# A change to a kernel

A Trainium2 kernel in Tile. Each change is traced through the code before it is run; then its result is given, and at the end why.

## The inputs

From the reference program:

~~~python
D_MODEL = 2048
BATCH = 1
SEQ = 256
DEPTH = 1
N_META = 16
CHUNK = 64
MIX_WIDTH = D_MODEL
GLA_WIDTH = MIX_WIDTH // 2
POOL_WIDTH = MIX_WIDTH - GLA_WIDTH
GLA_HEADS = 4
GLA_DV = GLA_WIDTH // GLA_HEADS
GLA_DK = GLA_DV // 2
GLA_KW = GLA_HEADS * GLA_DK
GATE_RANK = 16
GATE_TAU = 16.0
POOL_WINDOWS = (2, 4, 8, 16)
POOL_GROUPS = len(POOL_WINDOWS)
POOL_GC = POOL_WIDTH // POOL_GROUPS
D_FF = 4 * D_MODEL
EPS = 1e-6
SPLIT_POINTS = (
    GLA_KW,
    2 * GLA_KW,
    2 * GLA_KW + GLA_WIDTH,
    2 * GLA_KW + 2 * GLA_WIDTH,
    2 * GLA_KW + 2 * GLA_WIDTH + GATE_RANK,
)
D_IN = 2 * GLA_KW + 2 * GLA_WIDTH + GATE_RANK + POOL_WIDTH
kernel_name = "hybrid_gla_multiscale_pool_meta"
_drawn_inputs = setup_inputs
def setup_inputs(seed: int = 0) -> dict:
    key = jax.random.key(seed)
    ks = jax.random.split(key, 16)
    f32 = jnp.float32
    nrm = lambda k, shape, s: jax.random.normal(k, shape, f32) * s
    return {
        "x": nrm(ks[0], (BATCH, SEQ, D_MODEL), 1.0),
        "meta_tokens": nrm(ks[1], (N_META, D_MODEL), 1.0),
        "norm1_w": 1.0 + nrm(ks[2], (DEPTH, D_MODEL), 0.02),
        "w_in": nrm(ks[3], (DEPTH, D_MODEL, D_IN), D_MODEL ** -0.5),
        "gate_w2": nrm(ks[4], (DEPTH, GATE_RANK, GLA_KW), GATE_RANK ** -0.5),
        "gate_b": nrm(ks[5], (DEPTH, GLA_KW), 0.1),
        "gla_norm_w": 1.0 + nrm(ks[6], (DEPTH, GLA_DV), 0.02),
        "pool_w": nrm(ks[7], (DEPTH, POOL_GROUPS, POOL_GC, POOL_GC), POOL_GC ** -0.5),
        "pool_scale": 1.0 + nrm(ks[8], (DEPTH, POOL_WIDTH), 0.1),
        "w_out": nrm(ks[9], (DEPTH, MIX_WIDTH, D_MODEL), MIX_WIDTH ** -0.5),
        "norm2_w": 1.0 + nrm(ks[10], (DEPTH, D_MODEL), 0.02),
        "mlp_w1": nrm(ks[11], (DEPTH, D_MODEL, D_FF), D_MODEL ** -0.5),
        "mlp_w2": nrm(ks[12], (DEPTH, D_FF, D_MODEL), D_FF ** -0.5),
        "final_norm_w": 1.0 + nrm(ks[13], (D_MODEL,), 0.02),
    }
def setup_inputs(seed=0):
    import zlib
    import numpy as np
    out = dict(_drawn_inputs(seed))
    spreads = {}
    factors = {'norm1_w': 3.012,
     'gate_b': 3.486,
     'gla_norm_w': 20.308,
     'norm2_w': 10.806,
     'final_norm_w': 21.343,
     'pool_scale': 3.202}
    for name, (base, spread) in spreads.items():
        noise = np.random.default_rng([zlib.crc32(name.encode()), seed]).standard_normal(out[name].shape)
        drawn = base * np.exp(spread * noise) if base else spread * noise
        out[name] = __import__('jax').numpy.asarray(drawn.astype(out[name].dtype))
    for name, factor in factors.items():
        out[name] = (out[name] * factor).astype(out[name].dtype)
    return out
~~~

## The kernel

This version passes the check below.

~~~python
from contextlib import ExitStack
import concourse.bass as bass
import concourse.tile as tile
from concourse import mybir
from concourse._compat import with_exitstack
F32 = mybir.dt.float32
F32R = mybir.dt.float32r
I32 = mybir.dt.int32
AF = mybir.ActivationFunctionType
ALU = mybir.AluOpType
PSUM = bass.MemoryType.PSUM
P = 128
D = 2048
KD = D // P
S = 256
NT = S // P
META = 16
L = META + S
H = 4
DK = 128
DV = 256
RANK = 16
FF = 4 * D
GROUPS = 8
EPS = 1e-6
MAGIC = 0x5F3759DF
C_TRI, C_AFH, C_AFT, C_AFM, C_ID, C_ONE, C_MASK = 0, 128, 192, 320, 416, 544, 672
N_TRI, N_CONST = 416, 800
REP = 6
@with_exitstack
def hybrid_gla_pool_kernel(
    ctx: ExitStack,
    tc: tile.TileContext,
    wts: bass.AP,
    xT: bass.AP,
    x: bass.AP,
    meta: bass.AP,
    w_glr: bass.AP,
    gate_w2: bass.AP,
    rows: bass.AP,
    cols: bass.AP,
    pool_w: bass.AP,
    const: bass.AP,
    out: bass.AP,
):
    nc = tc.nc
    act, dve, pe = nc.scalar, nc.vector, nc.tensor
    cp = ctx.enter_context(tc.tile_pool(name="cp", bufs=1))
    mp = ctx.enter_context(tc.tile_pool(name="mp", bufs=4))
    rawp = ctx.enter_context(tc.tile_pool(name="rawp", bufs=4))
    hip = ctx.enter_context(tc.tile_pool(name="hip", bufs=4))
    lop = ctx.enter_context(tc.tile_pool(name="lop", bufs=4))
    banks = ctx.enter_context(ExitStack())
    accp = banks.enter_context(tc.tile_pool(name="accp", bufs=4, space=PSUM))
    gpp = banks.enter_context(tc.tile_pool(name="gpp", bufs=4, space=PSUM))
    gstack = ctx.enter_context(ExitStack())
    big = gstack.enter_context(tc.tile_pool(name="big", bufs=1))
    gt = gstack.enter_context(tc.tile_pool(name="gt", bufs=4))
    gq = gstack.enter_context(tc.tile_pool(name="gq", bufs=1))
    def acc():
        return accp.tile([P, 512], F32, tag="acc", name="acc")
    def gp():
        return gpp.tile([P, 512], F32, tag="gp", name="gp")
    def split(raw, hi, lo):
        act.copy(out=hi, in_=raw)
        last_lo[:] = [dve.tensor_tensor(out=lo, in0=raw, in1=hi.bitcast(F32), op=ALU.subtract)]
    last_lo = []
    side = []
    def idle():
        pass
    riders = []
    def run_side():
        while side:
            f = side.pop(0)
            f()
            if f not in riders:
                break
    def raw_chunk(ci, parts=1):
        raw = rawp.tile([P, 2048], F32, tag="raw", name="raw")
        n = 2048 // parts
        for i in range(parts):
            nc.sync.dma_start(out=raw[:, i * n : (i + 1) * n], in_=wts[ci, :, i * n : (i + 1) * n])
        return raw
    def halves(raw):
        res = []
        for hf in range(2):
            hi = hip.tile([P, 1024], F32R, tag="hi", name="hi")
            lo = lop.tile([P, 1024], F32R, tag="lo", name="lo")
            split(raw[:, hf * 1024 : (hf + 1) * 1024], hi, lo)
            res.append((hi, lo))
        return res
    cst = cp.tile([P, N_CONST], F32, name="cst")
    ident = cst[:, C_ID : C_ID + P]
    col = cp.tile([P, 24], F32, name="col")
    n2, psc = col[:, 0:16], col[:, 16:24]
    one = cp.tile([P, 1], F32, name="one")
    dve.memset(one, 1.0)
    warm = cp.tile([P, 512], mybir.dt.bfloat16, name="warm")
    dve.memset(warm, 1.0)
    ps = gp()
    for _ in range(9):
        pe.matmul(ps, warm[:, :P], warm, start=True, stop=True)
    u_hi = big.tile([P, KD, L], F32R, tag="u_hi", name="u_hi")
    u_lo = big.tile([P, KD, L], F32R, tag="u_lo", name="u_lo")
    def load_x(k0, n, eng=nc.sync):
        st = mp.tile([P, 4, L + 1], F32, tag="m", name="xTs")
        eng.dma_start(out=st[:, :n], in_=xT[:, k0 : k0 + n, :])
        return st
    x_first = [load_x(k, 1, act) for k in range(2)]
    warm = cp.tile([P, 1], F32, name="warm1")
    act.activation(warm, one, AF.Exp)
    def make_u(k, st):
        w = st[:, L : L + 1]
        act.activation(u_hi[:, k, :], st[:, :L], AF.Copy, scale=w)
        dve.scalar_tensor_tensor(
            out=u_lo[:, k, :], in0=st[:, :L], scalar=w,
            in1=u_hi[:, k, :].bitcast(F32), op0=ALU.mult, op1=ALU.subtract,
        )
    early = gq.tile([P, 768], F32, tag="gw0", name="early")
    glr_raw, gb = early[:, 512:], early[:, :512]
    g2 = gq.tile([96, 512], F32, tag="gw1", name="g2")
    g2r = gq.tile([96, 512], F32R, name="g2r")
    gnw = gq.tile([P, DV], F32, name="gnw")
    def rsqrt(dst, ssq, n, parts, w):
        v = cp.tile([P, w], F32, tag="rs_v", name="rs_v", bufs=2)[:parts]
        a = cp.tile([P, w], F32, tag="rs_a", name="rs_a", bufs=2)[:parts]
        dve.tensor_scalar(out=v, in0=ssq, scalar1=1.0 / n, scalar2=EPS, op0=ALU.mult, op1=ALU.add)
        dve.tensor_scalar(
            out=dst.bitcast(I32), in0=v.bitcast(I32), scalar1=-0.5, scalar2=float(MAGIC),
            op0=ALU.mult, op1=ALU.add,
        )
        for _ in range(3):
            dve.tensor_tensor(out=a, in0=v, in1=dst, op=ALU.mult)
            dve.scalar_tensor_tensor(out=a, in0=a, scalar=-0.5, in1=dst, op0=ALU.mult, op1=ALU.mult)
            dve.scalar_tensor_tensor(out=dst, in0=a, scalar=1.5, in1=dst, op0=ALU.add, op1=ALU.mult)
    ssq1 = cp.tile([P, 3], F32, name="ssq1")
    dve.memset(ssq1, 1.0)
    rstd = cp.tile([P, 3], F32, name="rstd")
    rbc = cp.tile([P, L], F32, name="rbc")
    xn = {}
    def rms1_load(t):
        xn[t] = mp.tile([P, D], F32, tag="m", name="xn")
        nc.sync.dma_start(out=xn[t] if t < 2 else xn[t][:META], in_=x[:, t, :] if t < 2 else meta)
    def rms1_sum(t):
        v = xn[t] if t < 2 else xn[t][:META]
        act.activation(v, v, AF.Square, accum_out=ssq1[: P if t < 2 else META, t : t + 1])
    def rms1_end():
        rsqrt(rstd, ssq1, D, P, 3)
    def rms1_rows():
        ps = gp()
        for t in range(3):
            n = P if t < 2 else META
            o = META + t * P if t < 2 else 0
            dg = gt.tile([P, P], F32, tag="sm", name="dg")
            dve.tensor_scalar(
                out=dg[:n, :n], in0=ident[:n, :n], scalar1=rstd[:n, t : t + 1], scalar2=None, op0=ALU.mult
            )
            pe.matmul(ps[:, o : o + n], cst[:n, C_ONE : C_ONE + P], dg[:n, :n], start=True, stop=True)
        dve.tensor_copy(out=rbc, in_=ps[:, :L])
    def ws_strip(raws, lo_t, side=None):
        n = L - lo_t
        ps = [acc(), acc()]
        for c, raw in enumerate(raws):
            if callable(raw):
                raw = raw()
            for hf, (hi, lo) in enumerate(halves(raw)):
                for j in range(4):
                    k = c * 8 + hf * 4 + j
                    for m in range(2):
                        o = ps[m][:, :n]
                        cs = slice(j * 256 + m * P, j * 256 + (m + 1) * P)
                        pe.matmul(o, hi[:, cs], u_hi[:, k, lo_t:L], start=k == 0, stop=False)
                        pe.matmul(o, hi[:, cs], u_lo[:, k, lo_t:L], start=False, stop=False)
                        pe.matmul(o, lo[:, cs], u_hi[:, k, lo_t:L], start=False, stop=k == KD - 1)
                run_side()
        return [p[:, :n] for p in ps]
    def as_chunk(ps, ci, a_hi, a_lo, off, ks, k0, first, last):
        hs = halves(raw_chunk(ci))
        for j in range(4):
            hi, lo = hs[j // 2]
            cs = slice((j % 2) * 512, (j % 2 + 1) * 512)
            k = k0 + j
            for t in range(NT):
                ts = slice(off + t * P, off + (t + 1) * P)
                st, sp = first and j == 0, last and j == 3
                pe.matmul(ps[t], a_hi[:, k, ts], hi[:, cs], start=st, stop=False)
                pe.matmul(ps[t], a_hi[:, k, ts], lo[:, cs], start=False, stop=False)
                pe.matmul(ps[t], a_lo[:, k, ts], hi[:, cs], start=False, stop=sp)
            if j % 2:
                run_side()
    kp = [acc() for _ in range(H)]
    for c in range(4):
        raw = rawp.tile([P, 2048], F32, tag="raw", name="raw")
        xs = {}
        if c == 0:
            steps = ((0, 1), (1, 1), (2, 2))
        else:
            steps = ((0, 4),)
        for o, n in steps:
            st = x_first[o] if c == 0 and o < 2 else load_x(4 * c + o, n)
            for j in range(n):
                xs[o + j] = st[:, j]
            nc.sync.dma_start(
                out=raw[:, o * 512 : (o + n) * 512], in_=wts[c, :, o * 512 : (o + n) * 512]
            )
        w = []
        for hf in range(2):
            hi = hip.tile([P, 1024], F32R, tag="hi", name="hi")
            lo = lop.tile([P, 1024], F32R, tag="lo", name="lo")
            for j in (2 * hf, 2 * hf + 1):
                make_u(4 * c + j, xs[j])
                cs = slice((j % 2) * 512, (j % 2 + 1) * 512)
                split(raw[:, j * 512 : (j + 1) * 512], hi[:, cs], lo[:, cs])
            w.append((hi, lo))
        for jj in ((0,), (1,), (2, 3)) if c == 0 else ((0, 1), (2, 3)) if c < 3 else ((0, 1, 2, 3),):
            for m in range(H):
                for j in jj:
                    k = 4 * c + j
                    hi, lo = w[j // 2]
                    o = kp[m][:, :L]
                    cs = slice((j % 2) * 512 + m * P, (j % 2) * 512 + (m + 1) * P)
                    pe.matmul(o, hi[:, cs], u_hi[:, k, :], start=k == 0, stop=False)
                    pe.matmul(o, hi[:, cs], u_lo[:, k, :], start=False, stop=False)
                    pe.matmul(o, lo[:, cs], u_hi[:, k, :], start=False, stop=k == KD - 1)
    ci = 4
    nc.sync.dma_start(out=glr_raw, in_=w_glr)
    nc.sync.dma_start(out=cst, in_=const)
    nc.sync.dma_start(out=col, in_=cols)
    nc.sync.dma_start(out=g2, in_=gate_w2)
    nc.sync.dma_start(out=gb, in_=rows[:, 0:512].partition_broadcast(P))
    nc.sync.dma_start(out=gnw, in_=rows[:, 512:768].partition_broadcast(P))
    kT = [gq.tile([P, L], F32, name=f"kT{h}") for h in range(H)]
    for m in range(H):
        if m % 2:
            dve.tensor_copy(out=kT[m], in_=kp[m][:, :L])
        else:
            act.copy(out=kT[m], in_=kp[m][:, :L])
    def norm_k():
        for m in range(H):
            dve.tensor_tensor(out=kT[m], in0=kT[m], in1=rbc, op=ALU.mult)
            dve.tensor_tensor(out=kT[m][:, :META], in0=kT[m][:, :META], in1=rbc[:, :META], op=ALU.mult)
    def norm_k_late():
        rms1_rows()
        norm_k()
    cr = gq.tile([P, N_TRI], F32R, name="cr")
    act.copy(out=cr, in_=cst[:, :N_TRI])
    for t in range(3):
        side.append(lambda t=t: rms1_sum(t))
    side += [idle, rms1_end, idle, idle, norm_k_late]
    def first_loads():
        for t in range(3):
            rms1_load(t)
    side[:0] = [idle, idle, first_loads]
    def ws_next(lo_t=0):
        nonlocal ci
        a, b = ci, ci + 1
        ci += 2
        return ws_strip([lambda: raw_chunk(a), lambda: raw_chunk(b)], lo_t)
    gl = gq.tile([P, KD, 96], F32R, tag="vn2", name="gl")
    glr_v = glr_raw.rearrange("p (k c) -> p k c", c=RANK)
    for r in range(0, 96, 32):
        act.copy(out=gl[:, :, r : r + 16], in_=glr_v)
        dve.tensor_tensor(
            out=gl[:, :, r + 16 : r + 32], in0=glr_v, in1=gl[:, :, r : r + 16].bitcast(F32), op=ALU.subtract
        )
    act.copy(out=g2r, in_=g2)
    dve.tensor_tensor(out=g2r[32:64], in0=g2[32:64], in1=g2r[32:64].bitcast(F32), op=ALU.subtract)
    ps = acc()
    for k in range(KD):
        pe.matmul(ps[:96, :L], gl[:, k, :], u_hi[:, k, :], start=k == 0, stop=False)
        pe.matmul(ps[:96, :L], gl[:, k, :], u_lo[:, k, :], start=False, stop=k == KD - 1)
    glrT = gq.tile([96, L], F32R, name="glrT")
    act.copy(out=glrT, in_=ps[:96, :L])
    dve.tensor_tensor(out=glrT[64:96], in0=ps[64:96, :L], in1=glrT[64:96].bitcast(F32), op=ALU.subtract)
    lgs = []
    def log_gates():
        g, lg, l_hi, l_lo = (mp.tile([P, 3, 512], d, tag="m", name="lg") for d in (F32, F32, F32R, F32R))
        lgs.extend((l_hi, l_lo, g, lg))
        dve.memset(g[:, 2], 0.0)
        for t in (2, 0, 1):
            n = P if t < 2 else META
            o = META + t * P if t < 2 else 0
            ps = gp()
            pe.matmul(ps[:n], glrT[:, o : o + n], g2r, start=True, stop=True)
            dve.scalar_tensor_tensor(
                out=g[:n, t], in0=ps[:n], scalar=rstd[:n, t : t + 1], in1=gb[:n], op0=ALU.mult, op1=ALU.add
            )
        act.activation(lg, g, AF.Abs)
        act.activation(lg, lg, AF.Exp, scale=-1.0)
        act.activation(lg, lg, AF.Ln, bias=1.0)
    def log_gates_end():
        l_hi, l_lo, g, lg = lgs
        dve.scalar_tensor_tensor(out=lg, in0=g, scalar=0.0, in1=lg, op0=ALU.min, op1=ALU.subtract)
        split(lg, l_hi, l_lo)
    eG = [gq.tile([P, S], F32, name=f"eG{h}") for h in range(H)]
    kk = [gq.tile([P, 2, 3, 64], F32, name=f"kk{h}") for h in range(H)]
    RM = REP * META
    ke = [gq.tile([P, RM + P], F32, name=f"ke{h}") for h in range(H)]
    dtot = gq.tile([P, H], F32, name="dtot")
    def gates(h, t):
        hs = slice(h * DK, (h + 1) * DK)
        ps = gp()
        if t < 2:
            n = 320 if t == 0 else 192
            r = cr[:, C_TRI : C_TRI + n]
            for i in range(2):
                pe.matmul(ps[:, :n], lgs[i][:, t, hs], r, start=i == 0, stop=i == 1)
            ts = slice(t * P, (t + 1) * P)
            act.activation(eG[h][:, ts], ps[:, 0:128], AF.Exp)
            act.activation(
                kk[h][:, t, 0::2], ps[:, 0:128].rearrange("p (c b) -> p c b", c=2), AF.Exp, scale=-1.0
            )
            act.activation(kk[h][:, t, 1], ps[:, 128:192], AF.Exp)
            if t == 0:
                act.activation(ke[h][:, RM:], ps[:, 192:320], AF.Exp)
        else:
            r = cr[:META, C_AFM : C_AFM + RM]
            for i in range(2):
                pe.matmul(ps[:, :RM], lgs[i][:META, 2, hs], r, start=i == 0, stop=i == 1)
            act.activation(ke[h][:, :RM], ps[:, :RM], AF.Exp)
            kv = kT[h][:, META:].rearrange("p (t c b) -> p t c b", t=2, c=2)
            km = ke[h][:, :RM].rearrange("p (r c) -> p r c", c=META)
            kr = kT[h][:, :META].unsqueeze(1).to_broadcast([P, REP, META])
            dve.tensor_tensor(out=km, in0=kr, in1=km, op=ALU.mult)
            dve.tensor_tensor(out=ke[h][:, RM:], in0=kT[h][:, META : META + P], in1=ke[h][:, RM:], op=ALU.mult)
            for c, k0 in ((0, 0), (1, 0), (2, 1)):
                dve.tensor_tensor(out=kk[h][:, :, c], in0=kv[:, :, k0], in1=kk[h][:, :, c], op=ALU.mult)
            dve.tensor_tensor(
                out=dtot[:, h : h + 1], in0=eG[h][:, 63:64], in1=eG[h][:, 127:128], op=ALU.mult
            )
    side += [log_gates, idle, idle, log_gates_end, idle]
    for h in range(H):
        for t in range(2):
            side.append(lambda h=h, t=t: [gates(h, i) for i in ((0,), (1, 2))[t]])
    vn = [gq.tile([P, H * DV], F32, tag=f"vn{t}", name=f"vn{t}") for t in range(2)]
    vm = gq.tile([RM, H * DV], F32R, tag="vn2", name="vm")
    def values(i, p):
        vT = gt.tile([P, 512 + 2 * RM], F32, tag="tmp", name="vT")
        for m in range(2):
            dve.tensor_copy(out=vT[:, m * S : (m + 1) * S], in_=p[m][:, META:])
            o = 512 + m * RM
            dve.tensor_copy(
                out=vT[:, o : o + RM].rearrange("p (r c) -> p r c", c=META),
                in_=p[m][:, :META].unsqueeze(1).to_broadcast([P, REP, META]),
            )
        def back():
            vs = slice(i * 256, (i + 1) * 256)
            for t in range(2):
                ps = gp()
                for m in range(2):
                    o = m * S + t * P
                    pe.transpose(ps[:, m * P : (m + 1) * P], vT[:, o : o + P], ident)
                act.activation(vn[t][:, vs], ps[:, :256], AF.Copy, scale=rstd[:, t : t + 1])
            ps = gp()
            for m in range(2):
                o = 512 + m * RM
                pe.transpose(ps[:RM, m * P : (m + 1) * P], vT[:, o : o + RM], ident)
            act.activation(vm[:, vs], ps[:RM, :256], AF.Copy, scale=0.5)
            dve.scalar_tensor_tensor(
                out=vm[32:64, vs], in0=ps[32:64, :256], scalar=0.5,
                in1=vm[32:64, vs].bitcast(F32), op0=ALU.mult, op1=ALU.subtract,
            )
        riders.append(back)
        side.insert(side.index(norm_k_late) + 1 if norm_k_late in side else 0, back)
    for i in range(4):
        values(i, ws_next())
    qd = [gq.tile([P, S], F32, name=f"qd{h}") for h in range(H)]
    qi = [gq.tile([P, 3 * P], F32, name=f"qi{h}") for h in range(H)]
    far_sc = mp.tile([P, H, S], F32R, tag="m", name="far_sc")
    sm = [far_sc[:RM, h, :S] for h in range(H)]
    sx = [kT[h][:, META : META + P] for h in range(H)]
    sc = [gq.tile([P, S], F32, name=f"sc{h}") for h in range(H)]
    gw = [gq.tile([P, H * DV], F32, tag=f"gw{t}", name=f"gw{t}") for t in range(2)]
    ssqo = cp.tile([P, 2 * H], F32, name="ssqo")
    rso = cp.tile([P, 2 * H], F32, name="rso")
    def evac_q(h, p):
        dve.tensor_tensor(out=qd[h], in0=p, in1=rbc[:, META:], op=ALU.mult)
        dve.scalar_tensor_tensor(
            out=qd[h], in0=qd[h], scalar=float(DK) ** -0.5, in1=eG[h], op0=ALU.mult, op1=ALU.mult
        )
        qv = qd[h].rearrange("p (t c) -> p t c", t=2)
        iv = qi[h].rearrange("p (t c) -> p t c", t=3)[:, 0::2]
        act.copy(out=iv[:, :, :64], in_=qv[:, :, :64])
        for t in range(2):
            dve.tensor_scalar(
                out=iv[:, t, 64:], in0=qv[:, t, 64:], scalar1=eG[h][:, t * P + 63 : t * P + 64],
                scalar2=None, op0=ALU.mult,
            )
        dve.tensor_scalar(
            out=qi[h][:, P : 2 * P], in0=qi[h][:, 2 * P :], scalar1=dtot[:, h : h + 1], scalar2=None, op0=ALU.mult
        )
    def far(h):
        ps = gp()
        pe.matmul(ps[:RM, :S], ke[h][:, :RM], qi[h][:, :S], start=True, stop=True)
        pe.matmul(ps[:, S : S + P], ke[h][:, RM:], qi[h][:, 2 * P :], start=True, stop=True)
        act.copy(out=sm[h], in_=ps[:RM, :S])
        dve.tensor_tensor(
            out=sm[h][64:], in0=ps[64:RM, :S], in1=sm[h][64:].bitcast(F32), op=ALU.subtract
        )
        act.copy(out=sx[h], in_=ps[:, S : S + P])
    def scores(h):
        ps = gp()
        dve.memset(sc[h], 0.0)
        kf = kk[h].rearrange("p t c b -> p t (c b)")
        for t in range(2):
            for c in range(2):
                cs = slice(t * P + c * 64, t * P + (c + 1) * 64)
                pe.matmul(ps[:, cs], kf[:, t, 64 * c : 64 * c + P], qd[h][:, cs], start=True, stop=True)
        for t in range(2):
            ts = slice(t * P, (t + 1) * P)
            dve.copy_predicated(
                out=sc[h][:, ts], mask=cst[:, C_MASK : C_MASK + P].bitcast(I32), data=ps[:, ts]
            )
    def output(h, t):
        vs = slice(h * DV, (h + 1) * DV)
        ts = slice(t * P, (t + 1) * P)
        ps = gp()
        pe.matmul(ps[:, :DV], sm[h][:, ts], vm[:, vs], start=True, stop=False)
        if t:
            pe.matmul(ps[:, :DV], sx[h], vn[0][:, vs], start=False, stop=False)
        pe.matmul(ps[:, :DV], sc[h][:, ts], vn[t][:, vs], start=False, stop=True)
        i = t * H + h
        junk = gt.tile([P, 544], F32, tag="tmp", name="junk")[:, :DV]
        act.activation(junk, ps[:, :DV], AF.Square, accum_out=ssqo[:, i : i + 1])
        dve.tensor_tensor(out=gw[t][:, vs], in0=ps[:, :DV], in1=gw[t][:, vs], op=ALU.mult)
    def evac_r(s, ps):
        for t in range(2):
            g = gw[t][:, s * 512 : (s + 1) * 512]
            act.activation(g, ps[t], AF.Silu, scale=rstd[:, t : t + 1])
            for h in range(2):
                dve.tensor_tensor(
                    out=g[:, h * DV : (h + 1) * DV], in0=g[:, h * DV : (h + 1) * DV], in1=gnw, op=ALU.mult
                )
    for i in range(2):
        p = ws_next(META)
        for m in range(2):
            evac_q(2 * i + m, p[m])
            side.append(lambda h=2 * i + m: far(h))
            side.append(lambda h=2 * i + m: scores(h))
    def evac_hl(hi, lo, ps):
        act.copy(out=hi, in_=ps)
        dve.tensor_tensor(out=lo, in0=ps, in1=hi.bitcast(F32), op=ALU.subtract)
    for s in range(2):
        rp = [acc(), acc()]
        for c in range(4):
            as_chunk(rp, ci, u_hi, u_lo, META, 4, 4 * c, c == 0, c == 3)
            ci += 1
        evac_r(s, rp)
        for h in (2 * s, 2 * s + 1):
            for t in range(2):
                side.append(lambda h=h, t=t: output(h, t))
    mg = []
    def gla_norm(t):
        rsqrt(rso[:, t * H : (t + 1) * H], ssqo[:, t * H : (t + 1) * H], DV, P, H)
        for h in range(H):
            vs = slice(h * DV, (h + 1) * DV)
            dve.tensor_scalar(
                out=gw[t][:, vs], in0=gw[t][:, vs], scalar1=rso[:, t * H + h : t * H + h + 1],
                scalar2=None, op0=ALU.mult,
            )
    def gla_T(t, b):
        if not mg:
            mg.append(mp.tile([P, 8, S], F32R, tag="m", name="mg_hi"))
            mg.append(mp.tile([P, 8, S], F32R, tag="m", name="mg_lo"))
        ps = gp()
        for j in range(4):
            k = b * 4 + j
            pe.transpose(ps[:, j * P : (j + 1) * P], gw[t][:, k * P : (k + 1) * P], ident)
        pv = ps.rearrange("p (j c) -> p j c", c=P)
        ts = slice(t * P, (t + 1) * P)
        evac_hl(mg[0][:, 4 * b : 4 * b + 4, ts], mg[1][:, 4 * b : 4 * b + 4, ts], pv)
    for t in range(2):
        side.append(lambda t=t: gla_norm(t))
        for b in range(2):
            side.append(lambda t=t, b=b: gla_T(t, b))
    mo = []
    def pooling(g, p):
        pu = gt.tile([P, 2, L], F32, tag="tmp", name="pu")
        t0 = META - (2 << g)
        for m in range(2):
            dve.tensor_tensor(out=pu[:, m, t0:], in0=p[m], in1=rbc[:, t0:], op=ALU.mult)
        pw = gt.tile([P, 2, 256], F32, tag="pw", name="pw", bufs=2)
        nc.sync.dma_start(out=pw, in_=pool_w[:, g])
        def windows():
            cur, lo = pu, t0
            for i in range(g + 1):
                w = 1 << i
                nxt = gt.tile([P, 2, L], F32, tag="tmp", name="win")
                lo += w
                dve.tensor_tensor(
                    out=nxt[:, :, lo:], in0=cur[:, :, lo:], in1=cur[:, :, lo - w : L - w], op=ALU.add
                )
                cur = nxt
            y = gt.tile([P, 2, L], F32, tag="tmp", name="y")[:, :, META:]
            dve.scalar_tensor_tensor(
                out=y, in0=cur[:, :, META:], scalar=1.0 / (2 << g), in1=pu[:, :, META:],
                op0=ALU.mult, op1=ALU.subtract,
            )
            wh = gt.tile([P, 4, 256], F32R, tag="wh", name="wh", bufs=1)
            wl = gt.tile([P, 4, 256], F32R, tag="wl", name="wl", bufs=1)
            split(pw, wh[:, :2], wl[:, :2])
            split(y, wh[:, 2:], wl[:, 2:])
            ops.extend((wh, wl))
        ops = []
        def rest():
            wh, wl = ops
            if not mo:
                mo.append(mp.tile([P, 8, S], F32R, tag="m", name="mo_hi"))
                mo.append(mp.tile([P, 8, S], F32R, tag="m", name="mo_lo"))
            for m in range(2):
                ps = gp()
                for k in range(2):
                    ms = slice(m * P, (m + 1) * P)
                    pe.matmul(ps[:, :S], wh[:, k, ms], wh[:, 2 + k], start=k == 0, stop=False)
                    pe.matmul(ps[:, :S], wh[:, k, ms], wl[:, 2 + k], start=False, stop=False)
                    pe.matmul(ps[:, :S], wl[:, k, ms], wh[:, 2 + k], start=False, stop=k == 1)
                c = 2 * g + m
                act.activation(mo[0][:, c], ps[:, :S], AF.Copy, scale=psc[:, c : c + 1])
                dve.scalar_tensor_tensor(
                    out=mo[1][:, c], in0=ps[:, :S], scalar=psc[:, c : c + 1],
                    in1=mo[0][:, c].bitcast(F32), op0=ALU.mult, op1=ALU.subtract,
                )
        return [windows, idle, rest]
    for g in range(4):
        p = ws_next(META - (2 << g))
        if g == 3:
            while side:
                side.pop(0)()
            gstack.close()
            xy = ctx.enter_context(tc.tile_pool(name="xy", bufs=4))
            lp = ctx.enter_context(tc.tile_pool(name="lp", bufs=1))
            zt = ctx.enter_context(tc.tile_pool(name="zt", bufs=2))
            as1 = ctx.enter_context(tc.tile_pool(name="as1", bufs=1))
            gt = gstack.enter_context(tc.tile_pool(name="gt2", bufs=4))
        side[1:1] = pooling(g, p)
    h = lp.tile([P, NT, D], F32, name="h")
    for t in range(NT):
        nc.sync.dma_start(out=h[:, t, :], in_=x[:, t, :])
    ssq2 = cp.tile([P, NT, 4], F32, name="ssq2")
    rs2 = cp.tile([P, NT], F32, name="rs2")
    tot = cp.tile([P, NT], F32, name="tot")
    ssq3 = cp.tile([P, NT, 5], F32, name="ssq3")
    rs3 = cp.tile([P, NT], F32, name="rs3")
    u2 = [[xy.tile([P, 8, S], F32R, tag="xy", name="u2") for _ in range(2)] for _ in range(2)]
    ur = [gt.tile([P, 8, S], F32, tag=f"ur{i}", name=f"ur{i}", bufs=1) for i in range(2)]
    def add_h(p, t, a, b, ssq=None):
        hs = h[:, t, a:b]
        dve.tensor_tensor(out=hs, in0=p, in1=hs, op=ALU.add)
        if ssq is not None:
            junk = zt.tile([P, 512], F32, tag="r", name="junk2")[:, : b - a]
            act.activation(junk, hs, AF.Square, accum_out=ssq)
    def turn4(src):
        ps = gp()
        for j in range(4):
            pe.transpose(ps[:, j * P : (j + 1) * P], src[:, j * P : (j + 1) * P], ident)
        return ps
    def make_u2(s, t):
        pv = turn4(h[:, t, s * 512 : (s + 1) * 512]).rearrange("p (j c) -> p j c", c=P)
        ks, ts = slice(4 * s % 8, 4 * s % 8 + 4), slice(t * P, (t + 1) * P)
        raw, u_h, u_l = (u[:, ks, ts] for u in (ur[s // 2], *u2[s // 2]))
        w = n2[:, 4 * s : 4 * s + 4].unsqueeze(2).to_broadcast([P, 4, P])
        dve.tensor_tensor(out=raw, in0=pv, in1=w, op=ALU.mult)
        act.copy(out=u_h, in_=raw)
        dve.tensor_tensor(out=u_l, in0=raw, in1=u_h.bitcast(F32), op=ALU.subtract)
    wo = {}
    for src, s in (("g", 0), ("g", 1), ("o", 0), ("o", 1), ("g", 2), ("o", 2), ("g", 3), ("o", 3)):
        if src == "g":
            wo[s] = [acc(), acc()]
        a = mg if src == "g" else mo
        for c in range(2):
            as_chunk(wo[s], ci, a[0], a[1], 0, 4, 4 * c, src == "g" and c == 0, src == "o" and c == 1)
            ci += 1
        if src == "o":
            for t in range(NT):
                add_h(wo[s][t], t, s * 512, (s + 1) * 512, ssq2[:, t, s : s + 1])
            for t in range(NT):
                side.append(lambda s=s, t=t: make_u2(s, t))
    for t in range(NT):
        dve.tensor_reduce(out=tot[:, t : t + 1], in_=ssq2[:, t, :], axis=mybir.AxisListType.X, op=ALU.add)
    rsqrt(rs2, tot, D, P, NT)
    rs2q = cp.tile([P, NT], F32, name="rs2q")
    dve.tensor_tensor(out=rs2q, in0=rs2, in1=rs2, op=ALU.mult)
    rb2 = cp.tile([P, S], F32, name="rb2")
    def rms2_rows():
        ps = gp()
        for t in range(NT):
            dg = zt.tile([P, P], F32, tag="q", name="dg2")
            dve.tensor_scalar(out=dg, in0=ident, scalar1=rs2[:, t : t + 1], scalar2=None, op0=ALU.mult)
            pe.matmul(ps[:, t * P : (t + 1) * P], cst[:, C_ONE : C_ONE + P], dg, start=True, stop=True)
        dve.tensor_copy(out=rb2, in_=ps[:, :S])
    full = [mp.tile([P, 8, S], F32, tag="m", name="a") for _ in range(2)]
    ops_a, asp = {}, [as1]
    def blk(t, kh):
        return full[kh][:, :, t * P : (t + 1) * P]
    def norm_a(t, kh):
        ts = slice(t * P, (t + 1) * P)
        r = rb2[:, ts].unsqueeze(1).to_broadcast([P, 8, P])
        dve.tensor_tensor(out=blk(t, kh), in0=ur[kh][:, :, ts], in1=r, op=ALU.mult)
    def operand(i, t, kh, sign=1.0):
        a = blk(t, kh)
        hi, lo = (asp[-1].tile([P, 8, P], F32R, name=f"{n}{i}") for n in ("ah", "al"))
        if sign > 0:
            act.copy(out=hi, in_=a)
            dve.tensor_tensor(out=lo, in0=a, in1=hi.bitcast(F32), op=ALU.subtract)
        else:
            act.activation(hi, a, AF.Copy, scale=-1.0)
            dve.scalar_tensor_tensor(
                out=lo, in0=a, scalar=-1.0, in1=hi.bitcast(F32), op0=ALU.mult, op1=ALU.subtract
            )
        ops_a[i] = (hi, lo)
    def combine(dst, x0, x1, op):
        dve.tensor_tensor(out=blk(*dst), in0=blk(*x0), in1=blk(*x1), op=op)
    def prepare():
        def n11():
            norm_a(0, 0)
            operand(1, 0, 0)
        def n22():
            norm_a(1, 1)
            operand(4, 1, 1)
        def n21():
            norm_a(1, 0)
            norm_a(0, 1)
            gstack.close()
            asp.append(ctx.enter_context(tc.tile_pool(name="as2", bufs=1)))
        def s5():
            combine((1, 1), (1, 1), (1, 0), ALU.subtract)
            operand(5, 1, 1)
        def s67():
            combine((1, 0), (0, 0), (1, 0), ALU.subtract)
            combine((0, 0), (0, 0), (1, 1), ALU.add)
        def s3():
            operand(2, 0, 1)
            combine((0, 1), (0, 0), (0, 1), ALU.subtract)
        return [
            rms2_rows, n11, n22, n21, s5, s67, s3, lambda: operand(3, 0, 1),
            lambda: operand(6, 0, 0, -1.0), lambda: operand(7, 1, 0),
        ]
    rz = {}
    def z_pair():
        return [mp.tile([P, 8, S], F32R, tag="m", name=n) for n in ("z_hi", "z_lo")]
    def z_back(g, s, t, q):
        def back():
            z_hi, z_lo = rz[g]
            pv = turn4(q).rearrange("p (j c) -> p j c", c=P)
            ts = slice(t * P, (t + 1) * P)
            evac_hl(z_hi[:, 4 * s : 4 * s + 4, ts], z_lo[:, 4 * s : 4 * s + 4, ts], pv)
        return back
    side += prepare()
    rz[0] = z_pair()
    for s in range(2):
        ps = [acc(), acc()]
        for c in range(4):
            as_chunk(ps, ci, u2[c // 2][0], u2[c // 2][1], 0, 4, 4 * (c % 2), c == 0, c == 3)
            ci += 1
        for t in range(NT):
            r = zt.tile([P, 512], F32, tag="r", name="r")
            act.activation(r, ps[t], AF.Relu, scale=rs2q[:, t : t + 1])
            q = zt.tile([P, 512], F32, tag="q", name="q")
            dve.scalar_tensor_tensor(out=q, in0=ps[t], scalar=0.0, in1=r, op0=ALU.max, op1=ALU.mult)
            side.insert(t, z_back(0, s, t, q))
    while len(side) > 2:
        side.pop(0)()
    banks.close()
    accp = ctx.enter_context(tc.tile_pool(name="pair", bufs=3, space=PSUM))
    gpp = ctx.enter_context(tc.tile_pool(name="turn", bufs=2, space=PSUM))
    sump = ctx.enter_context(tc.tile_pool(name="sum", bufs=1, space=PSUM))
    def xy_load(c):
        raw = xy.tile([P, 2048], F32, tag="xy", name="blk")
        nc.sync.dma_start(out=raw, in_=wts[c])
        return raw
    def product(i, ps, raws, start):
        a_hi, a_lo = ops_a[i]
        for c in range(2):
            for hf, (hi, lo) in enumerate(halves(raws[c])):
                for j in range(2):
                    k = c * 4 + hf * 2 + j
                    cs = slice(j * 512, (j + 1) * 512)
                    kw = dict(skip_group_check=True)
                    pe.matmul(ps, a_hi[:, k], hi[:, cs], start=start and k == 0, stop=False, **kw)
                    pe.matmul(ps, a_hi[:, k], lo[:, cs], start=False, stop=False, **kw)
                    pe.matmul(ps, a_lo[:, k], hi[:, cs], start=False, stop=k == 7, **kw)
            run_side()
    def add_raw(dst, src):
        dve.tensor_tensor(out=dst, in0=dst, in1=src, op=ALU.add)
    def keep(ps, name):
        x = zt.tile([P, 512], F32, tag=name, name=name, bufs=1)
        act.copy(out=x, in_=ps)
        return x
    def hidden(g, s, t, ps, x, sign):
        q = zt.tile([P, 512], F32, tag="q", name="q")
        if x is None:
            r = ps
        else:
            r = zt.tile([P, 512], F32, tag="r", name="r")
            dve.tensor_tensor(out=r, in0=ps, in1=x, op=ALU.add)
        act.activation(q, r, AF.Relu, scale=sign)
        act.activation(q, q, AF.Square)
        side.append(z_back(g, s, t, q))
    def group(g):
        nonlocal ci
        base = ci
        ci += 16
        rz[g] = z_pair()
        z_hi, z_lo = rz[g - 1]
        pair = []
        def half(j):
            if j % 2 == 0:
                pair[:] = [acc(), acc()]
            as_chunk(pair, base + 8 + j, z_hi, z_lo, 0, 4, 4 * (j % 2), j % 2 == 0, j % 2 == 1)
            if j % 2:
                for t in range(NT):
                    add_h(pair[t], t, j // 2 * 512, (j // 2 + 1) * 512)
        b_a, b_d, b_b = (sump.tile([P, 512], F32, tag=n, name=n) for n in ("sa", "sd", "sb"))
        xs = [xy_load(base), xy_load(base + 1)]
        zs = [xy_load(base + 2), xy_load(base + 3)]
        product(1, b_a, xs, True)
        x1 = keep(b_a, "x1")
        add_raw(xs[0], zs[0])
        half(0)
        if g == 1:
            half(1)
        ys = [raw_chunk(base + 4), raw_chunk(base + 5)]
        add_raw(xs[1], zs[1])
        product(5, b_d, xs, True)
        x5 = keep(b_d, "x5")
        add_raw(xs[0], ys[0])
        if g > 1:
            half(1)
            add_raw(xs[1], ys[1])
            product(3, b_d, ys, False)
            half(2)
            add_raw(zs[0], ys[0])
            half(3)
            add_raw(zs[1], ys[1])
            product(6, b_a, xs, False)
        else:
            half(2)
            product(3, b_d, ys, False)
            with tc.issue_after(last_lo[0].ins):
                add_raw(xs[1], ys[1])
            half(3)
            with tc.issue_after(last_lo[0].ins):
                add_raw(zs[0], ys[0])
            product(6, b_a, xs, False)
        x2 = keep(b_a, "x2")
        hidden(g, 1, 0, b_d, x2, -1.0)
        vs = [raw_chunk(base + 6), raw_chunk(base + 7)]
        if g > 1:
            add_raw(xs[0], vs[0])
            half(4)
            add_raw(xs[1], vs[1])
            product(7, b_a, zs, False)
        else:
            half(4)
            with tc.issue_after(last_lo[0].ins):
                add_raw(zs[1], ys[1])
            product(7, b_a, zs, False)
            with tc.issue_after(last_lo[0].ins):
                add_raw(xs[0], vs[0])
        hidden(g, 1, 1, b_a, x5, -1.0)
        half(5)
        if g == 1:
            with tc.issue_after(last_lo[0].ins):
                add_raw(xs[1], vs[1])
        product(4, b_a, xs, False)
        hidden(g, 0, 1, b_a, None, 1.0)
        half(6)
        product(2, b_b, vs, True)
        hidden(g, 0, 0, b_b, x1, 1.0)
        half(7)
        del rz[g - 1]
    for g in range(1, GROUPS):
        group(g)
    while side:
        side.pop(0)()
    z_hi, z_lo = rz.pop(GROUPS - 1)
    e = [[xy.tile([P, 2048], F32R, tag="xy", name="e") for _ in range(2)] for _ in range(2)]
    fw = mp.tile([P, D], F32, tag="m", name="fw")
    nc.sync.dma_start(out=fw, in_=rows[:, 768 : 768 + D].partition_broadcast(P))
    dve.tensor_scalar(out=fw, in0=fw, scalar1=-1.0 / 8192.0, scalar2=None, op0=ALU.mult)
    def finish(t, w, ps, n):
        v, a, y, part = (cp.tile([P, 1], F32, name=f"fin{i}{t}") for i in range(4))
        dve.tensor_reduce(out=part, in_=ssq3[:, t, :n], axis=mybir.AxisListType.X, op=ALU.add)
        dve.tensor_scalar(out=part, in0=part, scalar1=D * EPS, scalar2=None, op0=ALU.add)
        hs = h[:, t, D - w :]
        dve.tensor_tensor(out=hs, in0=ps[:, :w], in1=hs, op=ALU.add)
        junk = zt.tile([P, 512], F32, tag="q", name="junk3")[:, :w]
        dve.scalar_tensor_tensor(
            out=junk, in0=hs, scalar=1.0, in1=hs, op0=ALU.mult, op1=ALU.mult, accum_out=ssq3[:, t, n : n + 1]
        )
        dve.tensor_scalar(
            out=v, in0=ssq3[:, t, n : n + 1], scalar1=part, scalar2=1.0 / D, op0=ALU.add, op1=ALU.mult
        )
        dve.tensor_scalar(
            out=y.bitcast(I32), in0=v.bitcast(I32), scalar1=-0.5, scalar2=float(MAGIC), op0=ALU.mult, op1=ALU.add
        )
        f = 3.0
        for i in range(3):
            dve.scalar_tensor_tensor(out=a, in0=y, scalar=v, in1=y, op0=ALU.mult, op1=ALU.mult)
            o = y if i < 2 else rs3[:, t : t + 1]
            dve.scalar_tensor_tensor(out=o, in0=a, scalar=-f, in1=y, op0=ALU.add, op1=ALU.mult)
            f = 12.0 if i == 0 else 768.0
        r, a0 = rs3[:, t : t + 1], D - 512
        o = out[t * P : (t + 1) * P]
        dve.scalar_tensor_tensor(out=hs, in0=hs, scalar=r, in1=fw[:, D - w :], op0=ALU.mult, op1=ALU.mult)
        if w < 512:
            act.activation(h[:, t, a0 : D - w], h[:, t, a0 : D - w], AF.Copy, scale=r)
        nc.sync.dma_start(out=o[:, a0:], in_=h[:, t, a0:])
        act.activation(h[:, t, 1024:a0], h[:, t, 1024:a0], AF.Copy, scale=r)
        act.dma_start(out=o[:, 1024:a0], in_=h[:, t, 1024:a0])
        dve.tensor_scalar(out=h[:, t, :1024], in0=h[:, t, :1024], scalar1=r, scalar2=None, op0=ALU.mult)
        nc.sync.dma_start(out=o[:, :1024], in_=h[:, t, :1024])
    tail = []
    for s in range(4):
        ws = []
        for c in range(2):
            raw = raw_chunk(ci)
            ci += 1
            if s == 2:
                for hf in range(2):
                    hi, lo = (p[:, hf * 1024 : (hf + 1) * 1024] for p in e[c])
                    split(raw[:, hf * 1024 : (hf + 1) * 1024], hi, lo)
                    ws.append((hi, lo))
            else:
                ws += halves(raw)
        tail.append(ws)
        todo = ((0, (s,)), (1, (s,))) if s < 2 else () if s == 2 else ((0, (2, 3)), (1, (2, 3)))
        for t, strips in todo:
            for q in strips:
                parts = 2 if (t, q) == (1, 3) else 1
                w = 512 // parts
                for i in range(parts):
                    ps = acc()
                    for k in range(8):
                        hi, lo = tail[q][k // 2]
                        cs = slice((k % 2) * 512 + i * w, (k % 2) * 512 + (i + 1) * w)
                        ts = slice(t * P, (t + 1) * P)
                        pe.matmul(ps[:, :w], z_hi[:, k, ts], hi[:, cs], start=k == 0, stop=False)
                        pe.matmul(ps[:, :w], z_hi[:, k, ts], lo[:, cs], start=False, stop=False)
                        pe.matmul(ps[:, :w], z_lo[:, k, ts], hi[:, cs], start=False, stop=k == 7)
                    a = q * 512 + i * w
                    if a + w == D:
                        finish(t, w, ps, 3 + t)
                        continue
                    add_h(ps[:, :w], t, a, a + w, ssq3[:, t, q + i : q + i + 1])
                    dve.tensor_tensor(
                        out=h[:, t, a : a + w], in0=h[:, t, a : a + w], in1=fw[:, a : a + w], op=ALU.mult
                    )
def _weights(np, w_in, w_out, w1, w2):
    def ws(a):
        n = a.shape[1] // 256
        b = a.reshape(2, 8, P, n, 256).transpose(3, 0, 2, 1, 4)
        return b.reshape(n * 2, P, 2048)
    def st(a):
        c, n = a.shape[0] // 512, a.shape[1] // 512
        b = a.reshape(c, 4, P, n, 512).transpose(3, 0, 2, 1, 4)
        return b.reshape(n, c, P, 2048)
    parts = [st(w_in[:, 512:1024]).reshape(-1, P, 2048), ws(w_in[:, 1024:2048]), ws(w_in[:, 0:512])]
    parts.append(st(w_in[:, 2048:3072]).reshape(-1, P, 2048))
    parts.append(ws(w_in[:, 3088:4112]))
    o = st(w_out)
    for s, half in ((0, 0), (1, 0), (0, 1), (1, 1), (2, 0), (2, 1), (3, 0), (3, 1)):
        parts.append(o[s, 2 * half : 2 * half + 2])
    a, b = st(w1), st(w2)
    def m1(g):
        parts.append(a[2 * g : 2 * g + 2].reshape(-1, P, 2048))
    def m2(g):
        parts.append(b[:, 2 * g : 2 * g + 2].reshape(-1, P, 2048))
    m1(0)
    for g in range(1, GROUPS):
        for kh, n in ((0, 0), (0, 1), (1, 1), (1, 0)):
            parts.append(a[2 * g + n, 2 * kh : 2 * kh + 2])
        m2(g - 1)
    m2(GROUPS - 1)
    return np.concatenate(parts, axis=0)
def _constants(np):
    c = np.zeros((P, N_CONST), np.float32)
    i = np.arange(P)
    same = (i[:, None] // 64) == (i[None, :] // 64)
    upto = same & (i[:, None] <= i[None, :])
    c[:, C_ID : C_ID + P] = np.eye(P)
    c[:, C_TRI : C_TRI + P] = upto / 16.0
    c[:, C_AFH : C_AFH + 64] = (same & (i[:, None] > i[None, :]))[:, :64] / 16.0
    c[:, C_AFT : C_AFT + P] = (i[:, None] > i[None, :]) / 16.0
    c[:, C_ONE : C_ONE + P] = 1.0
    c[:, C_MASK : C_MASK + P] = i[:, None] <= i[None, :]
    j = np.arange(META)
    c[:META, C_AFM : C_AFM + REP * META] = np.tile((j[:, None] > j[None, :]) / 16.0, (1, REP))
    return c
def kernel(**inputs):
    import numpy as np
    import concourse.bacc as bacc
    from concourse.bass_utils import run_bass_kernel_spmd
    f = {n: np.asarray(a) for n, a in inputs.items()}
    x, meta = f["x"][0], f["meta_tokens"]
    w_in = f["w_in"][0]
    seq = np.concatenate([meta, x], axis=0)
    g2 = np.tile(f["gate_w2"][0], (6, 1))
    arrays = {
        "wts": _weights(np, w_in, f["w_out"][0], f["mlp_w1"][0], f["mlp_w2"][0]),
        "xT": np.concatenate([seq, f["norm1_w"]], axis=0).T.reshape(KD, P, L + 1).transpose(1, 0, 2),
        "x": x.reshape(NT, P, D).transpose(1, 0, 2),
        "meta": meta,
        "w_glr": w_in[:, 3072:3088].reshape(KD, P, RANK).transpose(1, 0, 2).reshape(P, KD * RANK),
        "gate_w2": g2,
        "rows": np.concatenate([f["gate_b"][0], f["gla_norm_w"][0], f["final_norm_w"]])[None, :],
        "cols": np.concatenate(
            [f["norm2_w"][0].reshape(KD, P).T,
             f["pool_scale"][0].reshape(8, P).T], axis=1),
        "pool_w": f["pool_w"][0].reshape(4, 2, P, 256).transpose(2, 0, 1, 3),
        "const": _constants(np),
    }
    arrays = {f"in_{n}": np.ascontiguousarray(a) for n, a in arrays.items()}
    nc = bacc.Bacc("TRN2", target_bir_lowering=False, num_devices=1, dynamic_dma_scratch_size=2048)
    args = [
        nc.dram_tensor(n, a.shape, mybir.dt.from_np(a.dtype), kind="ExternalInput").ap()
        for n, a in arrays.items()
    ]
    args.append(nc.dram_tensor("out_0", (S, D), F32, kind="ExternalOutput").ap())
    with tile.TileContext(nc) as tc:
        hybrid_gla_pool_kernel(tc, *args)
    r = run_bass_kernel_spmd(nc, [arrays], core_ids=[0])
    return np.asarray(r.results[0]["out_0"]).reshape(1, S, D)
~~~

## The check

Each version is built for the chip and then run in the instruction-level simulator with its race detector on. The run must end, and the outputs must be finite and agree with the reference within bounds. A version can fail by a data race, a semaphore race, a deadlock, NaN or inf, wrong values, a read of memory that it has not written, or a refusal by the build. The simulator fills memory that was never written with NaN and refuses most reads of bytes that still belong to an earlier tile. Tile gives a tile its slot at its first write; tiles of one tag take their slots in the order in which the code first writes them, while other ready work may be reordered; a deadlock over slots is found when the kernel is built.

## Change 1, to the kernel above

~~~diff
--- before.py
+++ after.py
@@ -63,8 +63,8 @@
         return gpp.tile([P, 512], F32, tag="gp", name="gp")
     def split(raw, hi, lo):
         act.copy(out=hi, in_=raw)
-        last_lo[:] = [dve.tensor_tensor(out=lo, in0=raw, in1=hi.bitcast(F32), op=ALU.subtract)]
-    last_lo = []
+        lows.append(dve.tensor_tensor(out=lo, in0=raw, in1=hi.bitcast(F32), op=ALU.subtract))
+    lows = []
     side = []
     def idle():
         pass
@@ -290,8 +290,9 @@
         act.activation(lg, lg, AF.Ln, bias=1.0)
     def log_gates_end():
         l_hi, l_lo, g, lg = lgs
-        dve.scalar_tensor_tensor(out=lg, in0=g, scalar=0.0, in1=lg, op0=ALU.min, op1=ALU.subtract)
-        split(lg, l_hi, l_lo)
+        with tc.issue_after(lows[-1].ins):
+            dve.scalar_tensor_tensor(out=lg, in0=g, scalar=0.0, in1=lg, op0=ALU.min, op1=ALU.subtract)
+            split(lg, l_hi, l_lo)
     eG = [gq.tile([P, S], F32, name=f"eG{h}") for h in range(H)]
     kk = [gq.tile([P, 2, 3, 64], F32, name=f"kk{h}") for h in range(H)]
     RM = REP * META
@@ -328,8 +329,9 @@
             dve.tensor_tensor(
                 out=dtot[:, h : h + 1], in0=eG[h][:, 63:64], in1=eG[h][:, 127:128], op=ALU.mult
             )
-    side += [log_gates, idle, idle, log_gates_end, idle]
-    for h in range(H):
+    side += [log_gates, idle, idle, idle, idle, log_gates_end]
+    side.append(lambda: [gates(0, i) for i in range(3)])
+    for h in range(1, H):
         for t in range(2):
             side.append(lambda h=h, t=t: [gates(h, i) for i in ((0,), (1, 2))[t]])
     vn = [gq.tile([P, H * DV], F32, tag=f"vn{t}", name=f"vn{t}") for t in range(2)]
@@ -736,10 +738,10 @@
         else:
             half(2)
             product(3, b_d, ys, False)
-            with tc.issue_after(last_lo[0].ins):
+            with tc.issue_after(lows[-1].ins):
                 add_raw(xs[1], ys[1])
             half(3)
-            with tc.issue_after(last_lo[0].ins):
+            with tc.issue_after(lows[-1].ins):
                 add_raw(zs[0], ys[0])
             product(6, b_a, xs, False)
         x2 = keep(b_a, "x2")
@@ -752,15 +754,15 @@
             product(7, b_a, zs, False)
         else:
             half(4)
-            with tc.issue_after(last_lo[0].ins):
+            with tc.issue_after(lows[-1].ins):
                 add_raw(zs[1], ys[1])
             product(7, b_a, zs, False)
-            with tc.issue_after(last_lo[0].ins):
+            with tc.issue_after(lows[-1].ins):
                 add_raw(xs[0], vs[0])
         hidden(g, 1, 1, b_a, x5, -1.0)
         half(5)
         if g == 1:
-            with tc.issue_after(last_lo[0].ins):
+            with tc.issue_after(lows[-1].ins):
                 add_raw(xs[1], vs[1])
         product(4, b_a, xs, False)
         hidden(g, 0, 1, b_a, None, 1.0)
~~~

### Trace

1. Hunks in order.
 - Hunk 1: `split` appends its subtract to `lows` where it replaced `last_lo[0]`. The instruction, tiles and engines are the same.
 - Hunk 2: in `log_gates_end`, the `lg` combine and `split(lg, l_hi, l_lo)` go inside `tc.issue_after(lows[-1].ins)`. It touches the four tag "m" tiles `g, lg, l_hi, l_lo`.
 - Hunk 3: the side list moves `log_gates_end` two places later, drops one trailing `idle`, and merges the two entries of head 0 into one that runs `gates(0, 0..2)`. It touches gp banks, `eG[0]`, `kk[0]`, `ke[0]` and `dtot`.
 - Hunks 4 and 5: five `last_lo[0].ins` become `lows[-1].ins` in `group(1)`.

2. Names. `last_lo` was written only in `split` and read only in `group`; all five readers are renamed. `lows = []` is executed before the first `split` call, in the c == 0 loop. The list is only appended to, so `lows[-1]` is always the latest subtract, the value that `last_lo[0]` held. Inside `group(1)`, a `half` may call `run_side`, but `z_back` uses `evac_hl`, which appends nothing; in both versions the latest subtract is the last one of the `halves` call. The edges in `group(1)` are unchanged.

3. Side count before the change. `ws_strip` calls `run_side` once per half, which is 4 per strip. The list is `idle, idle, first_loads` (1 to 3), three sums (4 to 6), `idle` 7, `rms1_end` 8, `idle` 9 and 10, `norm_k_late` 11, `log_gates` 12, `idle` 13 and 14, `log_gates_end` 15, `idle` 16, then gates of head 0 at 17 and 18, head 1 at 19 and 20, head 2 at 21 and 22, head 3 at 23 and 24.

4. Side count after. `log_gates` is 12, four `idle` are 13 to 16, `log_gates_end` is 17, head 0 in full is 18, head 1 is 19 and 20, head 2 is 21 and 22, head 3 is 23 and 24. The entries after `norm_k_late` number 6 + 1 + 6 = 13, against 5 + 8 = 13 before, so everything behind them keeps its place.

5. Do the riders shift this count? `back` is in `riders`, so `run_side` runs it and continues to the next entry. After calls 4 and 8, `norm_k_late` is still listed, and both backs go directly behind it; call 12 therefore runs back 1, back 0 and `log_gates`. After call 12 back 2 goes to the front and call 13 runs it with an `idle`. After call 16 back 3 goes to the front, so call 17 runs back 3 and then `log_gates_end`. `idle` is not a rider, so each one ends its call.

6. Is any gate output read before it is traced? The first Q strip covers calls 17 to 20, and then `evac_q(0)` and `evac_q(1)` read `eG[0]`, `eG[1]`, `dtot[:, 0:1]` and `dtot[:, 1:2]`. Head 0 is complete at 18; head 1 writes `eG` at 19 and 20 and `dtot` at 20 (`gates(1, 2)`). The second strip covers 21 to 24, then `evac_q(2)` and `evac_q(3)` read heads 2 and 3, complete at 22 and 24. This has no spare call but is exact, and `far`/`scores` are appended later still.

7. Do the gates read finished log gates? `gates` reads `lgs[0]` and `lgs[1]`, that is `l_hi` and `l_lo`, in `pe.matmul(ps[:, :n], lgs[i][:, t, hs], r, ...)`. Their writer is traced at 17 and their first reader at 18. `kT` is normalised at 11, before `gates(0, 2)` multiplies by it. Within head 0 the order t = 0, 1, 2 is kept, so `ke[0][:, RM:]` and `eG[0]` are written before the t = 2 products.

8. PSUM. Call 18 takes three gp tiles in succession out of `bufs=4`. Each is released by the ScalarE exponentials of its own `gates` body, and call 17's back 3 takes three more released by ScalarE and VectorE reads. No gp tile has to be held until a later one is written, so at most there is waiting. Bank sharing between two live tiles does not arise, since each [P, 512] F32 tile fills 2 KiB, a whole bank by the Trainium skill's PSUM page.

9. Slots of tag "m". First writes are in the order `g` (memset), `lg` (Abs), `l_hi`, `l_lo`, then `far_sc` in `far(0)` behind call 24. Moving `log_gates_end` from 15 to 17 puts no other "m" tile between: the `xn` tiles are loaded at call 3 and last used by the sums at 4 to 6. `far_sc` can take the slot of `g`, free after the combine. `mg_hi` and `mg_lo` come later, when `lg` and, after head 3, `l_hi` and `l_lo` are done. The order is the former one.

10. Could the new edge form a cycle? At call 17, hf = 0 of the first Q chunk, `halves(raw)` has already traced both halves, since `enumerate(halves(raw))` receives the full list. So `lows[-1]` is the subtract of hf = 1, on VectorE. It needs the raw DMA, the ScalarE copy into `hi`, and a `lop` slot of four, freed by the matmuls of the half four back, in the previous value strip. Those matmuls read `u_hi`, `u_lo` and weights, and write `acc` banks. The banks taken earlier are freed by `values`, whose copies read PSUM into `vT`. Its "tmp" slot is freed by an earlier back, needing `ident` and `rstd`. None needs `lg`, `l_hi`, `l_lo` or any gate result.

11. ScalarE side of that edge. `split(lg, ...)` also has `act.copy(out=l_hi, in_=lg)`; the edge is only for VectorE instructions. Can that copy be queued ahead of the `hi` copy that the awaited subtract needs? It depends on the combine, which is behind the subtract, which is behind the `hi` copy, so it cannot be.

12. Does the edge hide a needed wait? It adds order on one engine and removes nothing. The combine still depends through tiles on Abs/Exp/Ln output and `g`, and the low part on `l_hi`; Tile's own semaphores for those accesses stay. The Trainium skill's VectorE page warns that engine order alone does not make a read-after-write safe; here nothing relies on the edge for data, since the weight subtract and `lg` share no bytes.

13. Operands and values. No instruction is new: the operands, dtypes and start partitions are as before, all at partition 0 in the moved code. The arithmetic per element is unchanged, and no space is added because no tile is added.

14. Weighing. The riskiest accesses are the matmul read of `l_hi`/`l_lo` in `gates(0, 0)`, now one call behind its writer, together with `evac_q(1)` reading `dtot[:, 1:2]` straight after call 20, as before. Both are closed by the count in `side += [log_gates, idle, idle, idle, idle, log_gates_end]` plus the single head 0 entry. The new edge points from an earlier instruction to later ones and meets no return path. The forecast is that the version runs with the same results.

Verdict before the run: it passes the check (chance of passing: 94 in 100).

### Result

The version passed the check. It also gave the right result on a Trainium2 chip.

## Why change 1 passed

A near version read memory that it had not written, or went out of bounds:

~~~text
RuntimeError: Attempt to read data for sbuf tensor eG1_473 (id: 54) accessed memory that's partially uninitialized
~~~

From that version to this one:

~~~diff
--- before.py
+++ after.py
@@ -330,6 +330,7 @@
                 out=dtot[:, h : h + 1], in0=eG[h][:, 63:64], in1=eG[h][:, 127:128], op=ALU.mult
             )
-    side += [log_gates, idle, idle, idle, log_gates_end, idle]
-    for h in range(H):
+    side += [log_gates, idle, idle, idle, idle, log_gates_end]
+    side.append(lambda: [gates(0, i) for i in range(3)])
+    for h in range(1, H):
         for t in range(2):
             side.append(lambda h=h, t=t: [gates(h, i) for i in ((0,), (1, 2))[t]])
~~~

The easiest place to break is the queue order. `run_side` is called four times per `ws_strip`, so the four value strips use calls 1 to 16 and the first Q strip uses 17 to 20. `evac_q(1)` follows directly and reads all of `eG[1]`.

Here `log_gates` falls on call 12 and `log_gates_end` on 17. `side.append(lambda: [gates(0, i) for i in range(3)])` is 18, and head 1 takes 19 and 20. `gates(1, 0)` writes the first 128 columns of `eG[1]`. `gates(1, 1)` and `gates(1, 2)`, both in call 20, write the other 128 columns and `dtot[:, 1:2]`.

The near version had three `idle`, then `log_gates_end` at 16, an `idle` at 17, head 0 at 18 and 19, and head 1 at 20 and 21. `evac_q(1)` then came before the second half was traced, which fits "eG1_473 ... partially uninitialized". The message names the tensor, not the reader; the reader is likely `in1=eG[h]` in `evac_q`.

Merging head 0 into one entry saves the call that the later `log_gates_end` costs. The deciding rule is in the code: a side task must be run before the text that consumes its output, since dependencies can only follow writes already traced. The new `issue_after` edge points back to a subtract that needs no gate result.

The trace in hindsight. The forecast was right, by the right cause: step 6, resting on the counts in steps 4 and 5, finds head 1 complete exactly at call 20, with no spare call.

Step 10 is false in one clause: "Its "tmp" slot is freed by an earlier back". The `gt` pool has `bufs=4`, and the only "tmp" tiles before call 17 are the four `vT`, so each has its own slot and waits for no `back`. The conclusion, no cycle, stands with one dependency fewer.

The result settles the doubt of steps 10 and 11: the edge built without deadlock. It also settles the call count of step 6, and the chip run gave the right result. No step rested on left-out lines.

To carry over. When tasks in a queue drained one per call are delayed, recount the call on which each task falls and compare it with the last call before the code that reads its output, for every half of the tile that the reader covers.
